# A change to a kernel

A Trainium2 kernel in Tile. Each change is traced through the code before it is run; then its result is given, and at the end why.

## The inputs

From the reference program:

~~~python
D_MODEL = 1024
BATCH = 1
SEQ = 1024
DEPTH = 1
DEC_BATCH = 1
DEC_SEQ = 32
PAST_LEN = 128
CHUNK = 64
D_MIX = D_MODEL
CONV_DIM = D_MIX // 2
CONV_WIDTH = 3
N_HEADS = 8
HEAD_DIM = (D_MIX - CONV_DIM) // N_HEADS
N_KV_HEADS = 2
GROUP = N_HEADS // N_KV_HEADS
N_IDX_HEADS = 8
IDX_DIM = 64
TOPK_MAX = 256
N_BUCKETS = 32
REL_MAX_DIST = 128
D_FF = 4 * D_MODEL
Q_BLOCK = 128
ALPHA = (2 * DEPTH) ** 0.25
BETA = (8 * DEPTH) ** -0.25
LN_EPS = 1e-5
NEG = -1e30
SPLIT_SIZES = (CONV_DIM, CONV_DIM, CONV_DIM, N_HEADS * HEAD_DIM, N_KV_HEADS * HEAD_DIM,
               N_KV_HEADS * HEAD_DIM, N_IDX_HEADS * IDX_DIM, IDX_DIM, N_IDX_HEADS)
D_IN_PROJ = sum(SPLIT_SIZES)
kernel_name = "hybrid_conv_dsa_streaming_step"
_drawn_inputs = setup_inputs
def setup_inputs(seed: int = 0) -> dict:
    key = jax.random.key(seed)
    ks = jax.random.split(key, 20)
    f32 = jnp.float32
    nrm = lambda k, shape, s: jax.random.normal(k, shape, f32) * s
    return {
        "x_prompt": nrm(ks[0], (BATCH, SEQ, D_MODEL), 1.0),
        "x_sample": nrm(ks[1], (DEC_BATCH, DEC_SEQ, D_MODEL), 1.0),
        "cache_k": nrm(ks[2], (DEPTH, DEC_BATCH, PAST_LEN, N_KV_HEADS, HEAD_DIM), 1.0),
        "cache_v": nrm(ks[3], (DEPTH, DEC_BATCH, PAST_LEN, N_KV_HEADS, HEAD_DIM), 1.0),
        "cache_kidx": nrm(ks[4], (DEPTH, DEC_BATCH, PAST_LEN, IDX_DIM), 1.0),
        "state_conv": nrm(ks[5], (DEPTH, DEC_BATCH, CONV_WIDTH - 1, CONV_DIM), 1.0),
        "w_in": nrm(ks[6], (DEPTH, D_MODEL, D_IN_PROJ), D_MODEL ** -0.5),
        "conv_w": nrm(ks[7], (DEPTH, CONV_WIDTH, CONV_DIM), CONV_WIDTH ** -0.5),
        "w_o": nrm(ks[8], (DEPTH, D_MIX, D_MODEL), BETA * D_MIX ** -0.5),
        "ln1_g": 1.0 + nrm(ks[9], (DEPTH, D_MODEL), 0.02),
        "ln1_b": nrm(ks[10], (DEPTH, D_MODEL), 0.02),
        "w_ff1": nrm(ks[11], (DEPTH, D_MODEL, D_FF), D_MODEL ** -0.5),
        "w_ff2": nrm(ks[12], (DEPTH, D_FF, D_MODEL), BETA * D_FF ** -0.5),
        "ln2_g": 1.0 + nrm(ks[13], (DEPTH, D_MODEL), 0.02),
        "ln2_b": nrm(ks[14], (DEPTH, D_MODEL), 0.02),
        "rel_bias": nrm(ks[15], (N_BUCKETS, N_HEADS), 0.1),
    }
def setup_inputs(seed=0):
    import zlib
    import numpy as np
    out = dict(_drawn_inputs(seed))
    spreads = {}
    factors = {'ln1_g': 2.73, 'ln1_b': 2.764, 'ln2_g': 2.748, 'ln2_b': 2.873, 'rel_bias': 8.0}
    for name, (base, spread) in spreads.items():
        noise = np.random.default_rng([zlib.crc32(name.encode()), seed]).standard_normal(out[name].shape)
        drawn = base * np.exp(spread * noise) if base else spread * noise
        out[name] = __import__('jax').numpy.asarray(drawn.astype(out[name].dtype))
    for name, factor in factors.items():
        out[name] = (out[name] * factor).astype(out[name].dtype)
    return out
~~~

## The kernel

This version passes the check below. Parts that the changes do not touch are left out, as marked.

~~~python
import math
from contextlib import ExitStack
import numpy as np
import concourse.bass as bass
import concourse.tile as tile
from concourse import mybir
from concourse._compat import with_exitstack
F32 = mybir.dt.float32
F32R = mybir.dt.float32r
BF16 = mybir.dt.bfloat16
I32 = mybir.dt.int32
AF = mybir.ActivationFunctionType
OP = mybir.AluOpType
PSUM = bass.MemoryType.PSUM
DRAM = bass.MemoryType.DRAM
T, TP, TS, D = 1056, 1024, 32, 1024
KALL = 1184
CHUNKS = [(0, 384), (384, 384), (768, 288)]
H, Q = 528, 264
QUARTERS = [(792, Q), (528, Q), (264, Q), (0, Q)]
CLASSIC = (14, 30, 15, 31)
PAIRS = [(0, 1, 2, 3, 4), (5, 6, 7, 8, 9), (10, 11, 12, 13)]
IDX_CHUNKS = [(256, 384), (640, 416)]
Q_LO = 256
ALPHA = 2.0 ** 0.25
EPS = 1e-5
TB = 3
SB = 6
LB = 6
PB = 3
MMB, QKB, TRB, PVB = 1, 2, 3, 1
WB, RB = 3, 2
WB2, RB2, XR = 6, 3, 4
NEGP = -(2.0 ** 100)
LOWEST = -(2.0 ** 126)
BIG = 2.0 ** 127
KP = 160
PLAN = (
# ... lines 39 to 48 left out
MID = tuple("w00 w01 w02 x20 w03 w04 l10 l11 l12 x10 w05 w06 w07 l00 f00 f10 f01 l01 f11 l02 x00 tt "
            "f20 f30 f21 f31 f02 f12 f22 f32 f03 f13 f23 f33".split())
def native(t, g2, i0):
    return t == 7
E = mybir.EngineType
ORDERED = {E.DVE, E.Activation, E.Pool, E.PE, E.SP}
def f32(ap):
    return ap.bitcast(F32)
@with_exitstack
def hybrid_layer(ctx, tc, xT, win, wkw, wo, w1, w2, ckT, cv, ckiT, scT, cw, lnp, rb, cst, oh,
                 yT, kT_o, vT_o, kiT_o, pc_o, sc_o):
    nc = tc.nc
    V, S, G, PE = nc.vector, nc.scalar, nc.gpsimd, nc.tensor
    consts = ctx.enter_context(tc.tile_pool(name="consts", bufs=1))
    dram = ctx.enter_context(tc.tile_pool(name="dram", bufs=1, space=DRAM))
    big = ctx.enter_context(tc.tile_pool(name="big", bufs=1))
    area = big.tile([128, 8 * T], F32R, name="area")
    small = ctx.enter_context(tc.tile_pool(name="small", bufs=3))
    early = ExitStack()
    wp = early.enter_context(tc.tile_pool(name="wp", side="right", bufs=WB))
    scr = early.enter_context(tc.tile_pool(name="scr", side="right", bufs=1))
    def new_whl():
        return wp.tile([128, 2, 512], F32R, name="whl")
    def new_wraw():
        return wp.tile([128, 512], F32, name="wraw", bufs=RB)
    phase1 = ExitStack()
    ph = phase1.enter_context(tc.tile_pool(name="ph", bufs=1))
    proj_phase = ExitStack()
    pa = proj_phase.enter_context(tc.tile_pool(name="pa", bufs=1))
    psum = proj_phase.enter_context(tc.tile_pool(name="psum", bufs=1, space=PSUM))
    def mm_ps():
        return psum.tile([128, 512], F32, name="mm", bufs=3)
    def qk_ps():
        return psum.tile([128, 512], F32, name="qk", bufs=4)
    def tr_ps():
        return psum.tile([128, 512], F32, name="tr", bufs=1)
    def split(raw, hi, lo, lo_eng=None, hi_eng=None):
        if hi_eng is None:
            S.activation(hi, raw, AF.Copy)
        else:
            hi_eng.tensor_copy(hi, raw)
        (lo_eng or G).tensor_tensor(lo, raw, f32(hi), op=OP.subtract)
    def load_w(src, K, M):
        his, los = [], []
        for k0 in range(0, K, 4):
            hl = new_whl()
            hi, lo = hl[:, 0, :4 * M], hl[:, 1, :4 * M]
            raw = new_wraw()[:, :4 * M]
            nc.sync.dma_start(raw, src[:, k0 * M:(k0 + 4) * M])
            split(raw, hi, lo)
            for k in range(4):
                his.append(hi[:, k * M:(k + 1) * M])
                los.append(lo[:, k * M:(k + 1) * M])
        return his, los
    def dense(ps, wh, wl, xh, xl, cols):
        K = len(xh)
        for k in range(K):
            a, b = xh[k][:, cols], xl[k][:, cols]
            PE.matmul(ps, wh[k], a, start=(k == 0), stop=False)
            PE.matmul(ps, wh[k], b, start=False, stop=False)
            PE.matmul(ps, wl[k], a, start=False, stop=(k == K - 1))
    def part(o, i, n):
        return area[:, o + i * n:o + i * n + n]
    def tmp(shape, name, dt=F32, bufs=TB):
        n = int(np.prod(shape[1:]))
        t = pa.tile([128, 1200], dt, name=name, tag="t", bufs=bufs)
        v = t[:shape[0], :n]
        if len(shape) == 3:
            v = v.rearrange("p (a b) -> p a b", a=shape[1])
        return v
    def stg(shape, name, dt=F32):
        n = int(np.prod(shape[1:]))
        t = pa.tile([128, 384], dt, name=name, tag="g", bufs=SB)
        v = t[:shape[0], :n]
        if len(shape) == 3:
            v = v.rearrange("p (a b) -> p a b", a=shape[1])
        return v
    def slot(shape, name, dt=F32R):
        n = int(np.prod(shape[1:]))
        t = pa.tile([128, T], dt, name=name, tag="s", bufs=8)
        v = t[:shape[0], :n]
        if len(shape) == 3:
            v = v.rearrange("p (a b) -> p a b", a=shape[1])
        return v
    kih = tmp([128, KALL], "kih", F32R)
    kil = tmp([128, KALL], "kil", F32R)
    xt = [big.tile([128, 2, T], F32R, name=f"xh{i}", tag=f"big{i}") for i in range(4)]
# ... lines 136 to 139 left out
    def load_x(k, m, c0, n):
        raw = slot([128, m, n], "xraw", F32)
        nc.sync.dma_start(raw, xsrc[:, k:k + m, c0:c0 + n])
        split(raw, xt[k // 2][:, k % 2:k % 2 + m, c0:c0 + n], xl2[:, k:k + m, c0:c0 + n], lo_eng=V)
# ... lines 144 to 148 left out
    cs = consts.tile([128, 384], F32, name="cs")
    nc.sync.dma_start(cs, cst)
    ident, anti, ones = cs[:, 0:128], cs[:, 128:256], cs[:, 256:384]
    lnw = consts.tile([128, 4, 8], F32, name="lnw")
    nc.scalar.dma_start(lnw, lnp)
    cwt = consts.tile([128, 4, 3], F32, name="cwt")
    nc.scalar.dma_start(cwt, cw)
    eps = consts.tile([128, 1], F32, name="eps")
    V.memset(eps, EPS)
    antir = consts.tile([128, 128], F32R, name="antir")
# ... lines 159 to 162 left out
    def proj(src, M, chunks, evac, w=None):
        wh, wl = w or load_w(src, 8, M)
        for c0, n in chunks:
            ps = mm_ps()
            dense(ps[:M, :n], wh, wl, xh, xl, slice(c0, c0 + n))
            evac(ps, c0, n)
    def key_col(c0, n):
        if c0 + n > TP:
            m = TP - c0
            return [(0, m, KP + c0), (m, n - m, 128)]
        return [(0, n, KP + c0)]
    ckr = small.tile([64, 128], F32, name="ckr", bufs=1)
    nc.scalar.dma_start(ckr, ckiT)
    wi = consts.tile([128, 9, 8], F32, name="wi")
    def evac_kw(ps, c0, n):
        raw = stg([72, n], "kw_raw")
        V.tensor_copy(raw, ps[:72, :n])
        nc.sync.dma_start(kiT_o[:, c0:c0 + n], raw[:64])
        for t in range(max(2, c0 // 128), (c0 + n + 127) // 128):
            R = 128 if t < 8 else 32
# ... lines 183 to 196 left out
    def stack_evac(ps, n, even, odd):
        S.activation(even[0:64], ps[0:64, :n], AF.Copy, scale=0.125)
        S.activation(odd[64:128], ps[64:128, :n], AF.Copy, scale=0.125)
        V.scalar_tensor_tensor(even[64:128], ps[0:64, :n], 0.125, f32(even[0:64]), op0=OP.mult, op1=OP.subtract)
        V.scalar_tensor_tensor(odd[0:64], ps[64:128, :n], 0.125, f32(odd[64:128]), op0=OP.mult, op1=OP.subtract)
    qi = [slot([128, T - Q_LO], f"qi{h}") for h in range(8)]
    def index_queries(chunk):
        for j in range(4):
            def evac_qi(ps, c0, n, j=j):
                o = slice(c0 - Q_LO, c0 - Q_LO + n)
                stack_evac(ps, n, qi[2 * j][:, o], qi[2 * j + 1][:, o])
            proj(win[j], 128, [chunk], evac_qi)
    def key_chunks(N):
        c = (N + 511) // 512
        return [(i * (N // c), N // c) for i in range(c)]
    score = {}
    def scores(t):
        R, N, k0 = (128, (t + 1) * 128, KP) if t < 8 else (32, 160, 0)
        s = ph.tile([128, N], F32, name=f"s{t}")
# ... lines 216 to 235 left out
    rbt = small.tile([32, 8], F32, name="rbt", bufs=1)
# ... lines 237 to 241 left out
    far = small.tile([8, 1], F32, name="far", bufs=1)
# ... lines 243 to 245 left out
    vd = dram.tile([8, 384], F32, name="vd")
    nc.sync.dma_start(vd, vb)
    kh = [ph.tile([128, KALL], F32R, name=f"kh{g}") for g in range(2)]
    kl = [ph.tile([128, KALL], F32R, name=f"kl{g}") for g in range(2)]
    def key_split(src, kc, m):
        for g in range(2):
            a, b = slice(64 * g, 64 * g + 64), slice(64 - 64 * g, 128 - 64 * g)
            for p in (a, b):
                S.activation(kh[g][p, kc:kc + m], src[a], AF.Copy)
            V.tensor_tensor(kl[g][a, kc:kc + m], src[a], f32(kh[g][a, kc:kc + m]), op=OP.subtract)
            V.tensor_copy(kl[g][b, kc:kc + m], f32(kl[g][a, kc:kc + m]))
# ... lines 257 to 259 left out
    def evac_k(ps, c0, n):
        raw = stg([128, n], "k_raw")
        S.activation(raw, ps[:, :n], AF.Copy)
        nc.sync.dma_start(kT_o[:, c0:c0 + n], raw)
        for o, m, kc in key_col(c0, n):
            key_split(ps[:, o:o + m], kc, m)
    proj(win[4], 128, CHUNKS, evac_k)
    vv = ph.tile([128, 10, 256], F32R, name="vv")
    def v_split(src, i, R):
        v3 = src.rearrange("p (g d) -> p g d", g=2)
        hi = vv[:R, i].rearrange("p (g d) -> p g d", g=4)[:, 0:4:3, :]
        S.activation(hi, v3, AF.Copy)
        V.tensor_tensor(vv[:R, i, 64:192].rearrange("p (g d) -> p g d", g=2), v3, f32(hi), op=OP.subtract)
    def evac_v(ps, c0, n):
        raw = stg([128, n], "v_raw")
        S.activation(raw, ps[:, :n], AF.Copy)
        nc.sync.dma_start(vT_o[:, c0:c0 + n], raw)
        for o in range(0, n, 128):
            R = min(128, n - o)
            vt = tr_ps()
            PE.transpose(vt[:R, :128], raw[:, o:o + R], ident)
            i = (c0 + o) // 128
            v_split(vt[:R, :128], i if i < 8 else 9, R)
# ... lines 283 to 289 left out
        def evac_gc(ps, c0, n, gc=gc):
            gc[c0] = stg([128, n], "gc")
            S.activation(gc[c0], ps[:, :n], AF.Copy)
# ... lines 293 to 296 left out
        def evac_h(ps, c0, n, gc=gc, u=u):
            m = min(n, TP - c0)
            V.tensor_tensor(u[:, 2 + c0:2 + c0 + m], ps[:, :m], gc[c0][:, :m], op=OP.mult)
            if m < n:
                V.tensor_tensor(u[:, TP + 4:T + 4], ps[:, m:n], gc[c0][:, m:n], op=OP.mult)
# ... lines 302 to 307 left out
        def evac_gb(ps, c0, n, u=u, i=i, ch=ch, cl=cl):
            y = stg([128, n], "y")
            m = min(n, TP - c0)
            for o, w, uc in ([(0, m, c0)] if m == n else [(0, m, c0), (m, n - m, TP + 2)]):
                yo = y[:, o:o + w]
                S.activation(yo, u[:, uc:uc + w], AF.Copy, scale=cwt[:, i, 0:1])
                for tap in (1, 2):
                    to = stg([128, n], "tap")[:, o:o + w]
                    S.activation(to, u[:, uc + tap:uc + tap + w], AF.Copy, scale=cwt[:, i, tap:tap + 1])
                    G.tensor_tensor(yo, yo, to, op=OP.add)
            V.tensor_tensor(y, ps[:, :n], y, op=OP.mult)
            split(y, ch[:, c0:c0 + n], cl[:, c0:c0 + n])
        proj(win[8 + 3 * i], 128, CHUNKS, evac_gb)
    qd = dram.tile([8, 128, T], F32R, name="qd")
    for j in range(4):
        def evac_q(ps, c0, n, j=j):
            qe, qo = stg([128, n], "qe", F32R), stg([128, n], "qo", F32R)
            stack_evac(ps, n, qe, qo)
            nc.sync.dma_start(f32(qd[2 * j, :, c0:c0 + n]), f32(qe))
            nc.sync.dma_start(f32(qd[2 * j + 1, :, c0:c0 + n]), f32(qo))
# ... lines 328 to 332 left out
    z = [big.tile([128, 2, T], F32, name=f"z{i}", tag=f"big{i}") for i in range(4)]
    def w_o_conv(d, w, ch, cl, cols, chunk, xr):
        c0, n = chunk
        ps = mm_ps()
        dense(ps[:, :n], *w, ch, cl, cols)
        nc.scalar.dma_start(xr, xT[d * 128:d * 128 + 128, c0:c0 + n])
        V.scalar_tensor_tensor(z[d // 2][:, d % 2, c0:c0 + n], xr, ALPHA, ps[:, :n], op0=OP.mult, op1=OP.add)
# ... lines 340 to 343 left out
    def topk(ts, on_act):
        nb = len(ts)
        cand = small.tile([128, nb], I32, name="cand")
        cnt = small.tile([128, nb], F32, name="cnt")
        v = small.tile([128, nb], I32, name="v")
        dims = [(score[t], score[t].shape[0], score[t].shape[1], 256 if t < 8 else 40) for t in ts]
        V.memset(cnt, 0.0)
        def junk(R, N):
            return scr.tile([128, 768], F32, name="junka" if on_act else "junk").bitcast(BF16)[:R, :N]
        def scratch(R, n, name):
            return scr.tile([128, 768], F32, name=name)[:R, :n]
# ... lines 355 to 374 left out
        if on_act:
            up = small.tile([128, 2, nb], F32, name="up", bufs=1)
# ... lines 377 to 386 left out
            x = small.tile([128, nb], I32, name="x", bufs=1)
# ... lines 388 to 390 left out
        for i, (s, R, N, k) in enumerate(dims):
            th = f32(cand[:R, i:i + 1])
            V.tensor_scalar(junk(R, N), s, th, -float(k), op0=OP.is_gt, op1=OP.add, accum_out=cnt[:R, i:i + 1])
            lim = small.tile([128, 1], F32, name="lim", bufs=1)
            V.tensor_scalar(lim[:R], cnt[:R, i:i + 1], -NEGP, None, op0=OP.mult)
            prev = 0.0
            for c, n in key_chunks(N):
# ... lines 398 to 401 left out
                if c + n < N:
                    carry = small.tile([128, 1], F32, name="carry", bufs=1)
# ... lines 404 to 411 left out
    pb = phase1.enter_context(tc.tile_pool(name="pb", reuse_waits="tile", bufs=1))
    psums = ExitStack()
    psum_m = psums.enter_context(tc.tile_pool(name="psum_m", reuse_waits="tile", bufs=MMB, space=PSUM))
    psum_b = phase1.enter_context(tc.tile_pool(name="psum_b", reuse_waits="tile", bufs=1, space=PSUM))
    def mm_ps():
        return psum_m.tile([128, 512], F32, name="mm_b")
    def st_ps():
        return psum_m.tile([128, 512], F32, name="st_b", bufs=1)
    def qk_ps():
        return psum_b.tile([128, 512], F32, name="qk_b", bufs=QKB)
    def tr_ps():
        return psum_b.tile([128, 512], F32, name="tr_b", bufs=TRB)
    qs_, ao_, done = {}, {}, {}
    def load_q(t, g):
        R = 128 if t < 8 else 32
        qs_[t, g] = pb.tile([128, 4, R], F32R, name="q", bufs=3)
        G.dma_start(qs_[t, g], qd[4 * g:4 * g + 4, :, t * 128:t * 128 + R].rearrange("h p t -> p h t"))
    def pv_ps():
        return psum_b.tile([128, 512], F32, name="pv_b", bufs=PVB)
    hh, hl = [], []
    for g in range(2):
        hh.append(pb.tile([128, 4, 256], F32R, name=f"hh{g}"))
        hl.append(pb.tile([128, 4, 256], F32R, name=f"hl{g}"))
        hr = pb.tile([128, 4, 256], F32, name="hr", tag="pt", bufs=PB)
# ... lines 436 to 440 left out
    edge = consts.tile([128, 256], F32, name="edge")
# ... lines 442 to 444 left out
    def at_part(chunk, lo):
        c0, n = chunk
        o = at_o[c0] + 4 * n * lo
        return area[:, o:o + 4 * n].rearrange("p (k t) -> p k t", k=4)
    def att_softmax(t, g2):
# ... lines 450 to 457 left out
        mx = small.tile([128, 2, 2], F32, name="mx")
        ls = []
        for i in range(2):
            L = pb.tile([128, 1024], F32, name="L", tag="L", bufs=LB)[:R, :N]
# ... lines 462 to 476 left out
        nm = small.tile([128, 2], F32, name="nm")
# ... lines 478 to 482 left out
        sm = small.tile([128, 2], F32, name="sm")
        for h in range(2):
            S.activation(ls[h], ls[h], AF.Exp, bias=nm[:R, h:h + 1], accum_out=sm[:R, h:h + 1])
        rs = small.tile([128, 2], F32, name="rs")
# ... lines 487 to 490 left out
    def att_values(t, g2, ls):
        R = 128 if t < 8 else 32
        kts = list(range(t + 1)) if t < 8 else [8, 9]
        g, q0 = g2 // 2, t * 128
        if g2 == 0:
            ao_[t] = pb.tile([128, 4, 128], F32, name="ao")
        ao = ao_[t]
        pv = pv_ps()
        for i0 in range(0, len(kts), 2):
            pair = kts[i0:i0 + 2]
            ps = tr_ps()
            for i, kt in enumerate(pair):
                K = 128 if kt < 9 else 32
# ... lines 504 to 506 left out
            pt = pb.tile([128, 2, 512], F32R, name="pt", tag="pt", bufs=PB)
# ... lines 508 to 514 left out
            for i, kt in enumerate(pair):
                K = 128 if kt < 9 else 32
# ... lines 517 to 532 left out
    def w_o_attn(d, c0, n, w=None):
        wh, wl = w or load_w(wo[d][:, 512:1024], 4, 128)
        ps = mm_ps()
        hi, lo = at_part((c0, n), 0), at_part((c0, n), 1)
        dense(ps[:, :n], wh, wl, [hi[:, k] for k in range(4)], [lo[:, k] for k in range(4)], slice(0, n))
        zs = z[d // 2][:, d % 2, c0:c0 + n]
        V.tensor_tensor(zs, ps[:, :n], zs, op=OP.add)
    def wide(name, n):
        return scr.tile([128, 768], F32, name=name).rearrange("p (a b) -> p a b", a=2)[:, :, :n]
    def ln_mean(c0, n, add_eng):
        cols = slice(c0, c0 + n)
        s1 = wide("junk", n)
        for i in range(1, 4):
            add_eng.tensor_tensor(s1, z[0][:, :, cols] if i == 1 else s1, z[i][:, :, cols], op=OP.add)
        mean = st_ps()
        for a in range(2):
            PE.matmul(mean[:, :n], ones, s1[:, a], start=(a == 0), stop=(a == 1))
        return mean
# ... lines 551 to 566 left out
    def ln_scale(c0, n, which, var):
        rstd = scr.tile([128, 384], F32, name="rstd")
        S.activation(rstd[:, :n], var[:, :n], AF.Sqrt, bias=eps)
        V.reciprocal(rstd[:, :n], rstd[:, :n])
        for j in range(8):
            zj = z[j // 2][:, j % 2, c0:c0 + n]
            V.scalar_tensor_tensor(zj, zj, lnw[:, 2 * which, j:j + 1], rstd[:, :n], op0=OP.mult, op1=OP.mult)
    def ln(c0, n, which, add_eng):
        mean = ln_mean(c0, n, add_eng)
        ln_scale(c0, n, which, ln_var(c0, n, add_eng, mean))
    def conv_job(d):
        w = load_w(wo[d][:, 0:512], 4, 128)
        w_o_conv(d, w, conv0_h, conv0_l, slice(0, 384), CHUNKS[0],
                 scr.tile([128, 768], F32, name="tie")[:, :384])
# ... lines 581 to 614 left out
    wp2 = ctx.enter_context(tc.tile_pool(name="wp2", reuse_waits="tile", bufs=1))
    ff = ctx.enter_context(tc.tile_pool(name="ff", reuse_waits="tile", bufs=1))
    psum2 = psums.enter_context(tc.tile_pool(name="psum2", reuse_waits="tile", bufs=6, space=PSUM))
    class Ring:
        def __init__(self, *parts, n):
            self.parts = [t[:, o + i * n:o + i * n + n] for t, o, m in parts for i in range(m)]
            self.at = -1
        def next(self):
            self.at += 1
            return self.parts[self.at % len(self.parts)]
    whl_ring = Ring((wp2.tile([128, WB2 * 1024], F32R, name="whl2"), 0, WB2), n=1024)
    wraw_ring = Ring((wp2.tile([128, RB2 * 512], F32, name="wraw2"), 0, RB2), n=512)
    xraw_t = wp2.tile([128, XR * H], F32, name="xraw2")
    xraw, r_ring = Ring((xraw_t, 0, XR), n=H), Ring((xraw_t, 0, 2 * XR), n=Q)
    B = 8 * H
    def part_tile(tag, dt, name):
        return (right[0] if tag == "t3" else ff).tile([128, B], dt, name=name, tag=tag)
    def new_whl():
        return whl_ring.next().rearrange("p (a b) -> p a b", a=2)
    def new_wraw():
        return wraw_ring.next()
    def mm_ps():
        return psum2.tile([128, 512], F32, name="mm2")
    def form_part(t, o=0):
        return t[:, o:o + B].rearrange("p (a k t) -> p a k t", a=2, k=4)
    bt = {n: part_tile(n, F32R, f"b{n}") for n in ("11", "21", "22", "12")}
    xf = {n: form_part(t) for n, t in bt.items()}
    zd = dram.tile([8, 128, T], F32, name="zd")
    hd = dram.tile([14, 7, 128, H], F32, name="hd")
    he = dram.tile([4, 128, T], F32, name="he")
    def x1_part(k, c0, n):
        b = xf[f"{1 + k // 4}{1 + c0 // H}"]
        o = c0 % H
        return b[:, 0, k % 4, o:o + n], b[:, 1, k % 4, o:o + n]
# ... lines 649 to 661 left out
    def ff1(e, w, chunk):
        c0, n = chunk
        ps = mm_ps()
        parts = [x1_part(k, c0, n) for k in range(8)]
        dense(ps[:, :n], *w, [a for a, _ in parts], [b for _, b in parts], slice(0, n))
        r = r_ring.next()
        S.activation(r, ps[:, :n], AF.Relu)
        V.tensor_tensor(r, ps[:, :n], r, op=OP.mult)
        nc.sync.dma_start(he[e, :, c0:c0 + n], r)
    right = []
    def combine_x1():
        early.close()
        rp = ctx.enter_context(tc.tile_pool(name="rp", side="right", reuse_waits="tile", bufs=1))
        right.append(rp)
        right.append(rp.tile([128, 4096], F32, name="at"))
        xf["t1"] = form_part(area, 0)
        xf["t2"] = form_part(area, B)
        xf["t3"] = form_part(part_tile("t3", F32R, "bt3"))
        xf["t4"] = form_part(part_tile("12", F32R, "bt4"))
        def split_sum(name, i, raw, eng):
            hi = xf[name][:, 0, 2 * i:2 * i + 2]
            S.activation(hi, raw, AF.Copy)
            eng.tensor_tensor(xf[name][:, 1, 2 * i:2 * i + 2], raw, f32(hi), op=OP.subtract)
# ... lines 685 to 699 left out
    acc_pool = ctx.enter_context(tc.tile_pool(name="acc", reuse_waits="tile", bufs=4, space=PSUM))
    def new_acc():
        return acc_pool.tile([128, 2, 512], F32, name="acc")[:, :, :Q]
    def halves(ap):
        return ap.rearrange("p (c t) -> p c t", c=2)
    def split_w(raw):
        hl = new_whl()
        split(raw, hl[:, 0], hl[:, 1])
        return hl
    def add_w(a, b, op):
        s = new_wraw()[:, :512]
        V.tensor_tensor(s, a, b, op=op)
        return s
    def three(ps, wh, wl, xhi, xlo, start, stop, more=False):
        PE.matmul(ps, wh, xhi, start=start, stop=False, skip_group_check=more)
        PE.matmul(ps, wh, xlo, start=False, stop=False, skip_group_check=more)
        PE.matmul(ps, wl, xhi, start=False, stop=stop, skip_group_check=more)
    class Step:
        def __init__(self, load=(), prep=(), mm=(), post=()):
            self.load, self.prep, self.mm, self.post = [list(a) for a in (load, prep, mm, post)]
    rings = [big.tile([128, 4, H], F32, name=f"ring{i}", tag=f"big{i}") for i in range(4)]
    at = right[1]
    aw = {n: Ring((at, 1024 * i, 2), n=512) for i, n in enumerate(("11", "21", "22", "12"))}
    def ff1_steps(p):
        unit = [rings[(2 * p + i // 4) % 4][:, i % 4] for i in range(7)]
        X, Y, Z, W, T1, T2, T4 = unit
        A, S_, acc = {}, {}, {}
        def load(name):
            def f():
                j, o = (16 * (name[0] == "2") + p, 512 * (name[1] == "2"))
                A[name] = aw[name].next()
                nc.sync.dma_start(A[name], w1[j][:, o:o + 512])
            return f
        def step(loads, form, to, xn, post):
            hl = []
            first = to.islower()
            def mm():
                if first:
                    acc[to] = new_acc()
                ps, b, w = acc[to.lower()], xf[xn], hl[0]
                for c in range(2):
                    for k in range(4):
                        cols = slice(c * Q, c * Q + Q)
                        three(ps[:, c], w[:, 0, k * 128:k * 128 + 128], w[:, 1, k * 128:k * 128 + 128],
                              b[:, 0, k, cols], b[:, 1, k, cols], first and k == 0, k == 3, not first)
            return Step([load(n) for n in loads], [lambda: hl.append(split_w(form()))], [mm], [lambda: post(acc[to.lower()])])
        def s1():
            S_[1] = add_w(A["21"], A["22"], OP.add)
            return S_[1]
        def s2():
            S_[2] = add_w(s1(), A["11"], OP.subtract)
            return S_[2]
        def e1(a):
            S.activation(halves(X), a, AF.Copy)
        def e6(b):
            V.tensor_tensor(halves(X), b, halves(X), op=OP.add)
        def e5(c):
            V.tensor_tensor(halves(Y), c, halves(X), op=OP.add)
        def e7(d):
            V.tensor_tensor(halves(Y), d, halves(Y), op=OP.add)
            V.scalar_tensor_tensor(Y, Y, 0.0, Y, op0=OP.max, op1=OP.mult)
            nc.sync.dma_start(hd[p, 2], Y)
        def e2(a):
            S.activation(halves(W), a, AF.Relu)
            V.tensor_tensor(halves(W), a, halves(W), op=OP.mult)
            nc.sync.dma_start(hd[p, 0], W)
        def e3(c):
            V.tensor_tensor(halves(Z), c, halves(X), op=OP.add)
            V.scalar_tensor_tensor(Z, Z, 0.0, Z, op0=OP.max, op1=OP.mult)
            V.tensor_tensor(T1, Z, W, op=OP.subtract)
            nc.sync.dma_start(hd[p, 3], T1)
            V.tensor_tensor(Z, Y, Z, op=OP.subtract)
            nc.sync.dma_start(hd[p, 5], Z)
            V.tensor_tensor(T2, Y, T1, op=OP.subtract)
            nc.sync.dma_start(hd[p, 4], T2)
        def e4(d):
            V.tensor_tensor(halves(X), d, halves(X), op=OP.add)
            V.scalar_tensor_tensor(X, X, 0.0, X, op0=OP.max, op1=OP.mult)
            nc.sync.dma_start(hd[p, 1], X)
            V.tensor_tensor(T4, X, T2, op=OP.subtract)
            nc.sync.dma_start(hd[p, 6], T4)
        steps = [
            step(["11"], lambda: A["11"], "a", "11", e1),
            step(["21", "22"], s2, "b", "t2", e6),
            step([], lambda: S_[1], "c", "t1", e5),
            step([], lambda: add_w(A["11"], A["21"], OP.subtract), "d", "t3", e7),
            step(["12"], lambda: A["12"], "A", "21", e2),
            step([], lambda: add_w(A["12"], S_[2], OP.subtract), "C", "22", e3),
            step([], lambda: A["22"], "D", "t4", e4),
        ]
        if p in (0, 13):
            steps.insert(1, steps.pop(4))
        return steps
    FORM = {"11": 0, "21": 1, "22": 2, "t1": 3, "t2": 4, "t3": 5, "t4": 6}
    z = []
    xhl = Ring((bt["21"], 0, 4), n=2 * H)
    n2_ring = Ring((at, 0, 5), n=512)
    rings2 = {}
    def ring2(name):
        if not rings2:
            w = part_tile("11", F32, "w_a")
            rings2["11"] = Ring((w, 0, 5), n=512)
            rings2["21"] = Ring((w, 2560, 3), n=512)
        if name == "12" and "12" not in rings2:
            w = part_tile("22", F32, "w_b")
            rings2["12"] = Ring((w, 0, 5), n=512)
            rings2["u"] = Ring((w, 2560, 3), n=H)
        if name == "22" or name == "21" and "22" not in rings2:
            if "22" not in rings2:
                w = part_tile("t3", F32, "w_c")
                rings2["21"].parts += Ring((w, 0, 2), n=512).parts
                rings2["22"] = Ring((w, 1024, 5), n=512)
                rings2["u"].parts += Ring((w, 3584, 1), n=H).parts
        if name in ("n1", "ln") and "n1" not in rings2:
            w = part_tile("12", F32, "w_d")
            rings2["n1"] = Ring((w, 0, 5), n=512)
            rings2["ln"] = Ring((w, 2560, 3), (at, 2560, 2), n=H)
        return rings2[name]
    def load_z(i):
        def f():
            z.append(big.tile([128, 2, T], F32, name=f"zz{i}", tag=f"big{i}"))
            nc.sync.dma_start(z[i], zd[2 * i:2 * i + 2].rearrange("j p t -> p j t"))
        return f
    def z_half(d, half):
        return z[d // 2][:, d % 2, half * H:half * H + H]
    def hidden_raw():
        return xraw.next()
    def keep(accs, ci, first):
        for d in range(4):
            if ci == 0 and first:
                S.activation(halves(rings2["u"].parts[d]), accs[d], AF.Copy)
            else:
                V.tensor_tensor(halves(rings2["u"].parts[d]), accs[d], halves(rings2["u"].parts[d]), op=OP.add)
    def add_z(m, half, scaled=False):
        def f(accs):
            for d in range(4):
                zs = halves(z_half(4 * m + d, half))
                if scaled:
                    V.scalar_tensor_tensor(zs, zs, ALPHA, accs[d], op0=OP.mult, op1=OP.add)
                else:
                    V.tensor_tensor(zs, accs[d], zs, op=OP.add)
        return f
    def fold(d):
        def f():
            for i, (m, half) in enumerate(((1, 0), (1, 1), (0, 1))):
                zs = z_half(4 * m + d, half)
                (V if i == 0 else G).tensor_tensor(zs, zs, rings2["u"].parts[d], op=OP.add)
        return f
    def ff2_chunk(ci, pairs):
        A, n1, n2, accs = {}, {}, {}, {}
        def load_a(name, p):
            def f():
                t = ring2(name).next()
                nc.sync.dma_start(t, w2[16 * (name[1] == "2") + p, :, 512 * (name[0] == "2"):][:, :512])
                A[name, p] = t
            return f
        def form_s2(p):
            n1[p], n2[p] = ring2("n1").next(), n2_ring.next()
            V.tensor_tensor(n1[p], A["21", p], A["22", p], op=OP.add)
            V.tensor_tensor(n2[p], n1[p], A["11", p], op=OP.subtract)
            return n2[p]
        def product(loads, form, to, xn, post):
            first = to.islower()
            to = to.lower()
            out = []
            for i, p in enumerate(pairs):
                got = {}
                def load_x(p=p, got=got):
                    got["x"] = hidden_raw()
                    nc.sync.dma_start(got["x"], hd[p, FORM[xn]])
                def prep(p=p, got=got):
                    got["w"] = split_w(form(p))
                    hl = xhl.next().rearrange("p (a b) -> p a b", a=2)
                    split(got["x"], hl[:, 0], hl[:, 1], lo_eng=V)
                    got["x"] = hl
                def mm(i=i, got=got):
                    if first and i == 0:
                        accs[to] = [new_acc() for _ in range(4)]
                    hl, x = got["w"], got["x"]
                    for d in range(4):
                        wh, wl = (hl[:, a, d * 128:d * 128 + 128] for a in range(2))
                        for c in range(2):
                            cols = slice(c * Q, c * Q + Q)
                            three(accs[to][d][:, c], wh, wl, x[:, 0, cols], x[:, 1, cols],
                                  first and i == 0, i == len(pairs) - 1, not first)
                out.append(Step([load_a(n, p) for n in loads] + [load_x], [prep], [mm]))
            out[-1].post.append(lambda: post(accs[to]))
            return out
        def by_features(form, xn, place, post, groups):
            got = {p: {} for p in pairs}
            def load(p):
                def f():
                    got[p]["raw"] = hidden_raw()
                    nc.sync.dma_start(got[p]["raw"], hd[p, FORM[xn]])
                return f
            def prep(*ps):
                def f():
                    raw = [form(p) for p in ps]
                    for p, r in zip(ps, raw):
                        w, x = place(pairs.index(p))
                        split(r, *w)
                        split(got[p]["raw"], *x, lo_eng=V)
                        got[p]["w"], got[p]["x"] = w, x
                return f
            def step(d, cs):
                acc = []
                def mm():
                    acc.append(new_acc())
                    for c in cs:
                        cols = slice(c * Q, c * Q + Q)
                        for i, p in enumerate(pairs):
                            wh, wl = (a[:, d * 128:d * 128 + 128] for a in got[p]["w"])
                            xhi, xlo = (a[:, cols] for a in got[p]["x"])
                            three(acc[0][:, c], wh, wl, xhi, xlo, i == 0, i == len(pairs) - 1)
                return Step(mm=[mm], post=[lambda: post(d, acc[0], cs)])
            return [load(p) for p in pairs], [prep(*ps) for ps in groups], step
        def new_pair():
            hl = new_whl()
            return hl[:, 0], hl[:, 1]
        def new_x():
            hl = xhl.next().rearrange("p (a b) -> p a b", a=2)
            return hl[:, 0], hl[:, 1]
        late = []
        def place5(i):
            return new_pair(), new_x()
        def place3(i):
            if i == 2:
                late.append(part_tile("22", F32R, "w3"))
            o = 1024 * (i - 2)
            w = new_pair() if i < 2 else (late[0][:, o:o + 512], late[0][:, o + 512:o + 1024])
            return w, tuple(area[:, (4 * i + j) * H:(4 * i + j) * H + H] for j in range(2))
        def post5(d, acc, cs):
            for m in (1, 0):
                zs = halves(z_half(4 * m + d, 1))
                V.tensor_tensor(zs, acc, zs, op=OP.add)
        def post3(d, acc, cs):
            for c in cs:
                zs = z_half(d, 1)[:, c * Q:c * Q + Q]
                V.tensor_tensor(zs, acc[:, c], zs, op=OP.add)
        P1 = product(["11"], lambda p: A["11", p], "a", "11", lambda a: keep(a, ci, True))
        P2 = product(["12"], lambda p: A["12", p], "A", "21", add_z(0, 0, ci == 0))
        P6 = product(["21", "22"], form_s2, "b", "t2", lambda a: keep(a, ci, False))
        P7 = product([], lambda p: add_w(A["11", p], A["21", p], OP.subtract), "c", "t3", add_z(1, 1, ci == 0))
        P4 = product([], lambda p: A["22", p], "C", "t4", add_z(1, 0, ci == 0))
        if ci == len(PAIRS) - 1:
            P5 = by_features(lambda p: n1[p], "t1", place5, post5, [(p,) for p in pairs])
            P3 = by_features(lambda p: add_w(A["12", p], n2[p], OP.subtract), "22", place3, post3, [pairs[:1], pairs[1:2], pairs[2:]])
            return P1, P2, P6, P7, P4, P5, P3
        P5 = product([], lambda p: n1[p], "d", "t1", add_z(1, 1))
        P3 = product([], lambda p: add_w(A["12", p], n2[p], OP.subtract), "D", "22", add_z(0, 1, ci == 0))
        return P1, P2, P6, P7, P4, P5, P3
    def run(steps, ahead, ahead_load):
        n, prepared = len(steps), 0
        for i in range(-ahead_load, n):
            if i + ahead_load < n:
                for f in steps[i + ahead_load].load:
                    f()
            while prepared < min(n, i + ahead + 1 if i > 0 else min(2, i + ahead + 1)):
                for f in steps[prepared].prep:
                    f()
                prepared += 1
            if i >= 0:
                for f in steps[i].mm + steps[i].post:
                    f()
    eh, ew = {}, {}
    def classic_x(e, half):
        got = []
        def load():
            got.append(ring2("ln").parts[e])
            nc.sync.dma_start(got[0], he[e, :, half * H:half * H + H])
        def prep():
            hi, lo = (area[:, i * H:i * H + H] for i in (4 * e + 2 * half, 4 * e + 2 * half + 1))
            split(got[0], hi, lo, lo_eng=V)
            eh[e, half] = hi, lo
        return load, prep
    ew_parts = []
    def classic_w(e, m):
        got = []
        def load():
            got.append(ring2("ln").parts[e][:, :512])
            nc.sync.dma_start(got[0], w2[CLASSIC[e], :, m * 512:m * 512 + 512])
        def prep():
            if not ew_parts:
                ew_parts.extend(Ring((part_tile(("11", "t3")[m], F32R, f"ew{m}"), 0, 8), n=512).parts)
            ts = [ew_parts.pop(0) for _ in range(2)]
            split(got[0], *ts)
            ew[e, m] = ts
        return load, prep
    def classic(d, half, c, ps):
        cols = slice(c * Q, c * Q + Q)
        o = d % 4 * 128
        for e in range(4):
            wh, wl = ew[e, d // 4]
            xhi, xlo = eh[e, half]
            three(ps, wh[:, o:o + 128], wl[:, o:o + 128], xhi[:, cols], xlo[:, cols], e == 0, e == 3)
    def unit(tag):
        return ring2("ln").parts[("s1", "s2", "sqa", "sqb", "rstd").index(tag)].rearrange("p (a b) -> p a b", a=2)
    def small_sum(pairs):
        ps = new_acc()[:, 0]
        for i, (a, b) in enumerate(pairs):
            PE.matmul(ps, a, b, start=(i == 0), stop=(i == len(pairs) - 1))
        return ps
    def scaled_out(c0, n, rstd, js):
        for j in js:
            zj = z[j // 2][:, j % 2, c0:c0 + n]
            V.scalar_tensor_tensor(zj, zj, lnw[:, 2, j:j + 1], rstd, op0=OP.mult, op1=OP.mult)
            S.activation(zj, zj, AF.Identity, bias=lnw[:, 3, j:j + 1])
            nc.sync.dma_start(yT[j * 128:j * 128 + 128, c0:c0 + n], zj)
    def ln2_parts(c0, n):
        cols = slice(c0, c0 + n)
        got = {}
        def total():
            got["s1"] = unit("s1")
            for i in range(1, 4):
                G.tensor_tensor(got["s1"], z[0][:, :, cols] if i == 1 else got["s1"], z[i][:, :, cols], op=OP.add)
        def centre():
            mean = small_sum([(ones, got["s1"][:, a]) for a in range(2)])
            got["s2"] = unit("s2")
            for i in range(4):
                zi = z[i][:, :, cols]
                V.tensor_tensor(zi, zi, mean[:, None].to_broadcast([128, 2, n]), op=OP.subtract)
                if i == 0:
                    S.activation(got["s2"], zi, AF.Square)
                else:
                    sq = unit("sqa" if i % 2 else "sqb")
                    S.activation(sq, zi, AF.Square)
                    G.tensor_tensor(got["s2"], got["s2"], sq, op=OP.add)
        def root():
            var = small_sum([(ones, got["s2"][:, a]) for a in range(2)])
            got["rstd"] = unit("rstd")[:, 0]
            S.activation(got["rstd"], var, AF.Sqrt, bias=eps)
            V.reciprocal(got["rstd"], got["rstd"])
        return (total, centre, root, lambda: scaled_out(c0, n, got["rstd"], range(4)),
                lambda: scaled_out(c0, n, got["rstd"], range(4, 8)))
    def plain_step(q, d):
        got = []
        def mm():
            got.append(new_acc()[:, 0])
            classic(d, q // 2, q % 2, got[0])
        def post():
            zs = z_half(d, q // 2)[:, q % 2 * Q:q % 2 * Q + Q]
            V.tensor_tensor(zs, got[0], zs, op=OP.add)
        return Step(mm=[mm], post=[post])
    def plain(q):
        return [plain_step(q, d) for d in range(8)]
    def last_quarter():
        c0, n = H + Q, Q
        cols = slice(c0, c0 + n)
        got = {}
        steps = plain(3)
        def ztile(d):
            return z[d // 2][:, d % 2, cols]
        def centre(d, e):
            e.tensor_tensor(ztile(d), ztile(d), got["off"], op=OP.add)
        def square(d):
            sq = got["sq"] = unit("sqa" if d % 2 else "sqb")[:, 0]
            sums = got["sums"]
            S.activation(sums[:, 1] if d == 0 else sq, ztile(d), AF.Square)
            if 0 < d < 7:
                V.tensor_tensor(sums[:, 0], ztile(0) if d == 1 else sums[:, 0], ztile(d), op=OP.add)
                V.tensor_tensor(sums[:, 1], sums[:, 1], sq, op=OP.add)
        def offset():
            mid = small_sum([(ones, z[0][:, a, cols]) for a in range(2)])
            got["off"] = n2_ring.parts[0][:, :Q]
            S.activation(got["off"], mid, AF.Copy, scale=-4.0)
            for i in range(4, 8):
                centre(i, G)
        def begin():
            got["sums"] = unit("s1")
            for i in range(4):
                centre(i, V)
                square(i)
        def end():
            sums = got["sums"]
            mean = small_sum([(ones, sums[:, 0]), (ones, ztile(7))])
            var = small_sum([(ones, sums[:, 1]), (ones, got["sq"])])
            mean2 = unit("s2")[:, 0]
            S.activation(mean2, mean, AF.Square)
            pair = unit("rstd")
            mean1, rstd = pair[:, 0], pair[:, 1]
            S.activation(mean1, mean, AF.Copy)
            for i in range(4):
                zi = z[i][:, :, cols]
                e, m = (V, mean) if i < 2 else (G, mean1)
                e.tensor_tensor(zi, zi, m[:, None].to_broadcast([128, 2, n]), op=OP.subtract)
                if i == 0:
                    V.tensor_tensor(mean2, var, mean2, op=OP.subtract)
                    S.activation(rstd, mean2, AF.Sqrt, bias=eps)
                if i == 1:
                    V.reciprocal(rstd, rstd)
                if i > 0:
                    scaled_out(c0, n, rstd, range(2 * i - 2, 2 * i if i < 3 else 8))
        steps[2].post.append(offset)
        steps[3].post.append(begin)
        for d in range(4, 8):
            steps[d].post.append(lambda d=d: square(d))
        steps[7].post.append(end)
        return steps
    steps = [st for p in range(14) for st in ff1_steps(p)]
    n = len(steps)
    for ci, pairs in enumerate(PAIRS):
        P1, P2, P6, P7, P4, P5, P3 = ff2_chunk(ci, pairs)
        steps += P1 + P2 + P6 + P7 + P4
        if ci < len(PAIRS) - 1:
            steps += P5 + P3
    for i in range(4):
        steps[n + (2, 3, 8, 9)[i]].load.append(load_z(i))
    for j in range(8):
        load, prep = classic_x(j % 4, j // 4)
        steps[n + 36 + 4 * j].load.append(load)
        steps[n + 36 + 4 * j].prep.append(prep)
    for j in range(4):
        P7[j].post.insert(0, fold(j))
    qs = [plain(0), plain(1), plain(2), last_quarter()]
    (load5, prep5, step5), (load3, prep3, step3) = P5, P3
    M5 = [step5(d, (0, 1)) for d in range(4)]
    M3 = [[step3(d, (c,)) for d in range(4)] for c in range(2)]
    steps += qs[0] + qs[1] + M5 + M3[0] + qs[2] + M3[1] + qs[3]
    for j in range(4):
        for m, st in enumerate((qs[0][j // 2], qs[0][4 + j // 2])):
            load, prep = classic_w(j, m)
            st.load.append(load)
            st.prep.append(prep)
        qs[0][5 + j // 2].load.append(load5[j])
        qs[1][3 + j].prep.append(prep5[j])
        M5[1 + j // 2].load.append(load3[j])
    M5[3].prep += prep3
    for q, when in ((0, (qs[1][0], qs[1][3], qs[1][6], M5[0], M5[1])),
                  (1, (M5[0], M5[2], M3[0][1], qs[2][0], qs[2][2])),
                  (2, (M3[1][0], M3[1][3], qs[3][2], qs[3][4], qs[3][5]))):
        for f, st in zip(ln2_parts(q * Q, Q), when):
            st.post.append(f)
    with tc.manual_schedule(engines=ORDERED):
        run(steps, 3, 6)
def _consts():
    cst = np.zeros((128, 384), np.float32)
    cst[:, 0:128] = np.eye(128)
    cst[:, 128:256] = np.eye(128)[::-1]
    cst[:, 256:384] = 1.0 / D
    rel = np.arange(384) - 255
    n = np.abs(rel)
    large = 8 + sum((n >= e).astype(np.int64) for e in (12, 16, 23, 32, 46, 64, 91))
    bucket = np.where(rel > 0, 16, 0) + np.where(n < 8, n, large)
    oh = (np.arange(32)[:, None] == bucket[None, :]).astype(np.float32)
    return cst, oh
def _tiles(w, cols):
    k = w.shape[0] // 128
    return w[:, cols].reshape(k, 128, -1).transpose(1, 0, 2).reshape(128, -1)
# ... lines 1148 to 1177 left out
_OUTS = [(D, T), (128, T), (128, T), (64, T), (128, 4, 2), (128, 4, 2)]
def kernel(**inputs):
    import concourse.bacc as _bacc
    from concourse.bass_utils import run_bass_kernel_spmd as _run
    nc = _bacc.Bacc("TRN2", target_bir_lowering=False, num_devices=1)
    arrays, args = {}, []
    for name, a in _layout({k: np.asarray(v) for k, v in inputs.items()}).items():
        a = np.ascontiguousarray(a)
        arrays[f"in_{name}_dram"] = a
        args.append(nc.dram_tensor(f"in_{name}_dram", a.shape, mybir.dt.from_np(a.dtype), kind="ExternalInput").ap())
    for i, shape in enumerate(_OUTS):
        args.append(nc.dram_tensor(f"out_{i}_dram", shape, F32, kind="ExternalOutput").ap())
    with tile.TileContext(nc, schedule_with_timeline_sim=True) as tc:
        hybrid_layer(tc, *args)
    r = _run(nc, [arrays], core_ids=[0])
    yT, kT, vT, kiT, pc, sc = (np.asarray(r.results[0][f"out_{i}_dram"]) for i in range(len(_OUTS)))
    def rows(a):
        return np.ascontiguousarray(a.T)
    def conv(a):
        return np.ascontiguousarray(a.transpose(2, 1, 0).reshape(1, 1, 2, 512))
# ... lines 1198 to 1202 left out
~~~

## The check

Each version is built for the chip and then run in the instruction-level simulator with its race detector on. The run must end, and the outputs must be finite and agree with the reference within bounds. A version can fail by a data race, a semaphore race, a deadlock, NaN or inf, wrong values, a read of memory that it has not written, or a refusal by the build. The simulator fills memory that was never written with NaN and refuses most reads of bytes that still belong to an earlier tile. Tile gives a tile its slot at its first write; tiles of one tag take their slots in the order in which the code first writes them, while other ready work may be reordered; a deadlock over slots is found when the kernel is built.

## Change 1, to the kernel above

~~~diff
--- before.py
+++ after.py
@@ -839,11 +839,10 @@
                 else:
                     V.tensor_tensor(zs, accs[d], zs, op=OP.add)
         return f
-    def fold(d):
+    def fold(d, m, half, eng):
         def f():
-            for i, (m, half) in enumerate(((1, 0), (1, 1), (0, 1))):
-                zs = z_half(4 * m + d, half)
-                (V if i == 0 else G).tensor_tensor(zs, zs, rings2["u"].parts[d], op=OP.add)
+            zs = z_half(4 * m + d, half)
+            eng.tensor_tensor(zs, zs, rings2["u"].parts[d], op=OP.add)
         return f
     def ff2_chunk(ci, pairs):
         A, n1, n2, accs = {}, {}, {}, {}
@@ -868,10 +867,10 @@
                     got["x"] = hidden_raw()
                     nc.sync.dma_start(got["x"], hd[p, FORM[xn]])
                 def prep(p=p, got=got):
-                    got["w"] = split_w(form(p))
+                    raw = form(p)
                     hl = xhl.next().rearrange("p (a b) -> p a b", a=2)
                     split(got["x"], hl[:, 0], hl[:, 1], lo_eng=V)
-                    got["x"] = hl
+                    got["x"], got["w"] = hl, split_w(raw)
                 def mm(i=i, got=got):
                     if first and i == 0:
                         accs[to] = [new_acc() for _ in range(4)]
@@ -897,8 +896,8 @@
                     raw = [form(p) for p in ps]
                     for p, r in zip(ps, raw):
                         w, x = place(pairs.index(p))
+                        split(got[p]["raw"], *x, lo_eng=V)
                         split(r, *w)
-                        split(got[p]["raw"], *x, lo_eng=V)
                         got[p]["w"], got[p]["x"] = w, x
                 return f
             def step(d, cs):
@@ -936,12 +935,13 @@
             for c in cs:
                 zs = z_half(d, 1)[:, c * Q:c * Q + Q]
                 V.tensor_tensor(zs, acc[:, c], zs, op=OP.add)
+        ends = ci == len(PAIRS) - 1
         P1 = product(["11"], lambda p: A["11", p], "a", "11", lambda a: keep(a, ci, True))
         P2 = product(["12"], lambda p: A["12", p], "A", "21", add_z(0, 0, ci == 0))
-        P6 = product(["21", "22"], form_s2, "b", "t2", lambda a: keep(a, ci, False))
-        P7 = product([], lambda p: add_w(A["11", p], A["21", p], OP.subtract), "c", "t3", add_z(1, 1, ci == 0))
-        P4 = product([], lambda p: A["22", p], "C", "t4", add_z(1, 0, ci == 0))
-        if ci == len(PAIRS) - 1:
+        P6 = product(["21", "22"] if ends else [], form_s2, "b", "t2", lambda a: keep(a, ci, False))
+        P7 = product([] if ends else ["21"], lambda p: add_w(A["11", p], A["21", p], OP.subtract), "c", "t3", add_z(1, 1, ci == 0))
+        P4 = product([] if ends else ["22"], lambda p: A["22", p], "C", "t4", add_z(1, 0, ci == 0))
+        if ends:
             P5 = by_features(lambda p: n1[p], "t1", place5, post5, [(p,) for p in pairs])
             P3 = by_features(lambda p: add_w(A["12", p], n2[p], OP.subtract), "22", place3, post3, [pairs[:1], pairs[1:2], pairs[2:]])
             return P1, P2, P6, P7, P4, P5, P3
@@ -1099,18 +1099,23 @@
     n = len(steps)
     for ci, pairs in enumerate(PAIRS):
         P1, P2, P6, P7, P4, P5, P3 = ff2_chunk(ci, pairs)
-        steps += P1 + P2 + P6 + P7 + P4
         if ci < len(PAIRS) - 1:
-            steps += P5 + P3
+            steps += P1 + P2 + P7 + P4 + P6 + P5 + P3
+        else:
+            steps += P1 + P2 + P6 + P7 + P4
     for i in range(4):
-        steps[n + (2, 3, 8, 9)[i]].load.append(load_z(i))
+        steps[n + (-1, 0, 8, 9)[i]].load.append(load_z(i))
     for j in range(8):
         load, prep = classic_x(j % 4, j // 4)
         steps[n + 36 + 4 * j].load.append(load)
         steps[n + 36 + 4 * j].prep.append(prep)
     for j in range(4):
-        P7[j].post.insert(0, fold(j))
+        d = (j + 3) % 4
+        P4[j].post[:0] = [fold(d, 1, 0, V), fold(d, 1, 1, G)]
     qs = [plain(0), plain(1), plain(2), last_quarter()]
+    P4[0].post.append(fold(3, 0, 1, V))
+    for d in range(3):
+        qs[0][2 * d].post.append(fold(d, 0, 1, G))
     (load5, prep5, step5), (load3, prep3, step3) = P5, P3
     M5 = [step5(d, (0, 1)) for d in range(4)]
     M3 = [[step3(d, (c,)) for d in range(4)] for c in range(2)]
~~~

### Trace

1. The hunks in order.
 - `fold` now takes one (m, half, eng) instead of looping over three. It touches `z` halves and `u` parts.
 - Product `prep`: the hidden split into `xhl` comes before the weight split into the `whl` ring.
 - `by_features` `prep`: the same swap.
 - Loads: for chunks 0 and 1, "21" moves from P6 to P7 and "22" from P6 to P4.
 - Order: chunks 0 and 1 become P1 P2 P7 P4 P6 P5 P3. Chunk 2 keeps its order.
 - `load_z(0)` and `load_z(1)` move from steps n+2, n+3 to n-1, n (tags big0, big1).
 - Folds move from P7 posts to P4 posts, and for (0,1) to `P4[0]` and `qs[0]` posts.

2. Timeline. There are 14·7 = 98 ff1 steps, so n = 98. `run(steps, 3, 6)` emits the load of step k at iteration k-6, its prep at k-3, and its mm and post at k; within an iteration loads come first, then preps, then mm and post.
 - Chunk 0: P1 n..n+4, P2 n+5..9, P7 n+10..14, P4 n+15..19, P6 n+20..24, P5 n+25..29, P3 n+30..34.
 - Chunk 1 starts at n+35.
 - Chunk 2: P1 n+70..73, P2 74..77, P6 78..81, P7 82..85, P4 86..89.
 - Then qs[0] is n+90..97, qs[1] n+98..105, M5 n+106..109.
 Step counts are unchanged, so `steps[n + 36 + 4 * j]` still points at real steps.

3. `fold` arguments. `z_half(4 * m + d, half)` and `rings2["u"].parts[d]` are SBUF fp32 operands. GpSimd is therefore legal here, since the Trainium skill's PSUM page bars it only from PSUM. `d` is bound as a parameter, so there is no late binding.

4. Product prep. `raw = form(p)`, then `split(got["x"], ...)` while `got["x"]` is still the raw tile, then `got["x"], got["w"] = hl, split_w(raw)`. Could `raw` be overwritten in between? Its possible sources are weight rings, n1/n2, or one `new_wraw` slot, and neither split calls `new_wraw`. The `whl` ring has WB2 = 6 slots: step k's slot returns with prep k+6 at iteration k+3, after mm k. `xhl` has 4: it returns with prep k+4 at iteration k+1, also after mm k. Both lifetimes hold.

5. `by_features` prep: the x destinations (`xhl` or `area`) and the w destinations are distinct memory. For `place3` with i = 2, `late` is still created inside `place` after `raw = [form(p) for p in ps]` has read A["12"]. The swap changes only issue order.

6. Do the moved loads create the rings in time? `keep` for chunk 0 runs in the post of n+4 and indexes `u.parts[d]` to d = 3, but "u" has only three parts until w_c exists. P7's first load, step n+10, is emitted at iteration n+4 before that post. `ring2("21")` meets `name == "21" and "22" not in rings2`, makes w_c and appends the fourth part. "u" itself exists from the "12" load of step n+5 at iteration n-1. So four parts are there.

7. Tag t3 for w_c. The previous tile bt3 is read by ff1 p = 13, whose order is 11, 21, t2, t1, t3, 22, t4 at steps 91..97, so last at 95. The first 21 part lies in w_a, so w_c's first write is now ScalarE's copy into `u.parts[3]` at n+4. That is still after step 95 in program order, so the slot is free without a cycle.

8. Ring reuse for A. Each of "11", "21", "22", "12" has 5 parts and a chunk has at most 5 pairs.
 - Chunk 0's P6 reads A11, A21, A22 in preps at n+17..n+21. Their loads are earlier: P7's at n+4..8, P4's at n+9..13.
 - Chunk 1's "11" loads start at iteration n+29, past n+21.
 - Chunk 1's "21" loads start at n+39.
 - A12 is read by P3 preps to n+31; chunk 1's "12" loads start at n+34.
 - Chunk 1 to chunk 2: P6's last prep is at n+56; chunk 2's "11" loads start at n+64 and its "21"/"22" loads at n+72.
 No part is overwritten before its last read.

9. n1 and n2. In chunk 0, P6 writes n1 at n+17+i and P5 reads it at n+22+i; P3 reads n2 at n+27+i. Chunk 1 rewrites both from n+52. Chunk 1's readers end at n+61 and n+66; chunk 2 writes from n+75. w_d (tag 12) is now made at n+17; bt4 was last read at step 97, and the first `ring2("ln")` call is at n+30 (step n+36's load). The creation order still works.

10. PSUM. `new_acc` gives 4 tiles of two banks each, all 8 banks. The a accumulators are last read in P2's post (n+9) before P7's mm allocates c; c is read by P7's and P4's posts (n+19) before P6 allocates b; b by n+24 before P5 allocates d. P4 ("C") continues directly after P7 ("c"), and P3 ("D") after P5 ("d"), so no foreign `start` intervenes. Each first product starts its own banks.

11. Values. `add_z` scaling at ci = 0: P7 scales (1,1) before P5 adds there, P4 scales (1,0), P3 scales (0,1), P2 scales (0,0). Each half is scaled once and first. `keep` copies in P1 of chunk 0 and adds in P6. The final P6 keep is at n+81, before the first fold at n+86.

12. Fold coverage. `d = (j + 3) % 4` gives 3, 0, 1, 2, so (1,0) and (1,1) are covered for all d. (0,1) gets d = 3 at `P4[0]` and d = 0, 1, 2 at qs[0][0], [2], [4]. All twelve folds occur once. The additions commute with `add_z(1,0)` at P4[3] and the later post5 and post3.

13. Are u parts freed before their memory is reused? Part 3 lies in w_c; `ew1` takes tag t3 in qs[0][4]'s prep, iteration n+91. Its last fold is at n+86, and the last A22 read is P4's prep at n+86. Parts 0..2 lie in w_b; `w3` takes tag 22 in M5[3]'s prep, iteration n+106. The last fold there is qs[0][4], n+94. `ew0` on tag 11 is written from n+87, while w_a's last read is P7's prep at n+82. Every old tile's last access precedes its successor's first write.

14. Do the late (0,1) folds precede the final use of those columns? Half 1 is normalised by q = 2's ln2 parts from M3[1][0], and by the last quarter, all after M5. `qs[0]` and `qs[1]` touch half 0 only. Tile orders GpSimd and VectorE accesses to the z tile.

15. Earlier `load_z`: iteration 91 for z[0] and 92 for z[1]. Their slots held rings[0] and rings[1]. With `rings[(2 * p + i // 4) % 4]`, p = 13 uses rings 2 and 3; p = 12 uses 0 and 1, ending in step 90's `e4` and its `hd[p, 6]` store. Those are emitted at iteration 90, so the load waits only on earlier instructions. z[2], z[3] arrive at n+2, n+3, after step 97 and before P7's post at n+14. The append order stays 0, 1, 2, 3.

16. Weighing. The riskiest new access is zz0 taking rings[0]'s slot at iteration 91, one iteration after its last use; it is closed by `unit = [rings[(2 * p + i // 4) % 4]...` with p = 13 on rings 2 and 3. Next is the delayed read of u parts 0..2, closed by `w3` coming only in `M5[3].prep`. `combine_x1` and `x1_out` are partly left out, but the change does not alter them. No fault was found; the forecast is a pass.

Verdict before the run: it passes the check (chance of passing: 93 in 100).

### Result

The version passed the check.

## Why change 1 passed

A near version deadlocked:

~~~text
DeadlockException: Deadlock detected!
Tile ew1_13631 (needed by I-13632, InstActivation from kernel.py::87) is waiting for a slot of tag 't3' of pool 'rp' (bufs=1); all of that tag's slots are held by w_c_10876.
If the tiles on a line above must be live at the same time, raise bufs= for their tag or give some of them another tag.
  line 1192, in kernel: with tile.TileContext(nc, schedule_with_timeline_sim=True) as tc:
~~~

From that version to this one:

~~~diff
--- before.py
+++ after.py
@@ -929,7 +929,7 @@
             return w, tuple(area[:, (4 * i + j) * H:(4 * i + j) * H + H] for j in range(2))
         def post5(d, acc, cs):
-            u = rings2["u"].parts[d]
-            V.tensor_tensor(halves(u), acc, halves(u), op=OP.add)
-            fold(d, 1, 1, G)()
+            for m in (1, 0):
+                zs = halves(z_half(4 * m + d, 1))
+                V.tensor_tensor(zs, acc, zs, op=OP.add)
         def post3(d, acc, cs):
             for c in cs:
@@ -1111,6 +1111,10 @@
         steps[n + 36 + 4 * j].prep.append(prep)
     for j in range(4):
-        P4[j].post.insert(0, fold(j, 1, 0, V))
+        d = (j + 3) % 4
+        P4[j].post[:0] = [fold(d, 1, 0, V), fold(d, 1, 1, G)]
     qs = [plain(0), plain(1), plain(2), last_quarter()]
+    P4[0].post.append(fold(3, 0, 1, V))
+    for d in range(3):
+        qs[0][2 * d].post.append(fold(d, 0, 1, G))
     (load5, prep5, step5), (load3, prep3, step3) = P5, P3
     M5 = [step5(d, (0, 1)) for d in range(4)]
@@ -1125,5 +1129,4 @@
         qs[1][3 + j].prep.append(prep5[j])
         M5[1 + j // 2].load.append(load3[j])
-        M3[0][j].post.append(fold(j, 0, 1, V))
     M5[3].prep += prep3
     for q, when in ((0, (qs[1][0], qs[1][3], qs[1][6], M5[0], M5[1])),
~~~

The easiest place to break was `u.parts[3]`. It lies in `w_c` (tag "t3"), whose slot `ew1` takes next through `part_tile(("11", "t3")[m], ...)`. With `ahead` 3, the first write of `ew1` comes in the prep of `qs[0][4]` (step n+94), at iteration n+91.

In this version every reader of part 3 is earlier. `d = (j + 3) % 4` makes `P4[0]` (n+86) fold d = 3 into (1,0) and (1,1), and `P4[0].post.append(fold(3, 0, 1, V))` adds the last one. The last `A["22", p]` read from `w_c` is in the prep of P4's last step, also at n+86.

The near version read part 3 in `post5` (`u = rings2["u"].parts[d]`) at `M5[3]`, n+109, and again through `M3[0][j].post.append(fold(j, 0, 1, V))` at n+113. So `w_c` still had readers behind `ew1` in the issue order fixed by `manual_schedule`. The message names this pair: `ew1_13631` waits for tag 't3', held by `w_c_10876`.

The deciding rule is in the message (bufs=1) and the code's order, which `manual_schedule` fixes here: under it an old tile's last access must not sit, directly or through what it depends on, behind its successor's first write. The deadlocked build gave no program, so nothing of it reaches a chip.

Parts 0 to 2 may wait until `qs[0][4]` because they lie in `w_b`, whose successor `w3` comes only at n+106.

The trace in hindsight. The forecast was right. No step's conclusion is false; step 14's words that `qs[0]` touches half 0 only hold for its plain sums, since its new folds write half 1. Step 13 decided it: part 3 in `w_c`, `ew1` at n+91, last fold at n+86, and `w3` at n+106 against n+94 all recount. Steps 7, 8, 9 and 15 also recount, `load_z` at 91 and 92 against p = 12's last step 90 included. Step 16 ranked `zz0` first and parts 0 to 2 next and did not name the `w_c` slot, whereas the near version broke on the slot that step 13 had closed. The pass settles step 15's `zz0` and the wait on parts 0 to 2 for the build and simulator only. Steps 6 to 9 rest on printed code; step 16 notes `combine_x1` and `x1_out` as partly left out, and the change does not touch them.

To carry over. When a change delays reads of a ring's parts, find which tile each part lies in, then compare that tile's last read with the first write of the next tile of its single-slot tag, counted in iterations of the manual schedule.
